# A change to a kernel

A Trainium2 kernel in Tile for eight cores. Each change is traced through the code before it is run; then its result is given, and at the end why.

## The inputs

From the reference program:

~~~python
D_MODEL = 1024
BATCH = 1
SEQ = 1024
DEPTH = 2
N_MIXERS = 2
N_SSD_LAYERS = (DEPTH + 1) // 2
N_CONV_LAYERS = DEPTH // 2
NORM_EPS = 1e-5
ADA_MODS = 6
SSD_EXPAND = 2
SSD_D_INNER = SSD_EXPAND * D_MODEL
SSD_HEAD_DIM = 64
SSD_N_HEADS = SSD_D_INNER // SSD_HEAD_DIM
SSD_N_GROUPS = 4
SSD_HEADS_PER_GROUP = SSD_N_HEADS // SSD_N_GROUPS
SSD_D_STATE = 128
SSD_CONV_K = 4
SSD_CHUNK = 128
SSD_CONV_DIM = SSD_D_INNER + 2 * SSD_N_GROUPS * SSD_D_STATE
SSD_IN_DIM = SSD_D_INNER + SSD_CONV_DIM + SSD_N_HEADS
DT_MIN = 1e-3
DT_MAX = 1e-1
SC_WIDTH = D_MODEL
SC_CONV_K = 3
D_FF = 4 * D_MODEL
kernel_name = "hybrid_ssd_shortconv_adaln_trunk"
~~~

The reference program's inputs, by name, type and shape, before any split over the cores:

~~~text
x: bfloat16 [1, 1024, 1024]
c: bfloat16 [1, 1024]
ada_w: bfloat16 [2, 1024, 6144]
ada_b: bfloat16 [2, 6144]
mix_norm_w: bfloat16 [2, 1024]
mlp_norm_w: bfloat16 [2, 1024]
mlp_up: bfloat16 [2, 1024, 4096]
mlp_down: bfloat16 [2, 4096, 1024]
ssd_in_w: bfloat16 [1, 1024, 5152]
ssd_conv_w: bfloat16 [1, 4, 3072]
ssd_conv_b: bfloat16 [1, 3072]
ssd_dt_bias: bfloat16 [1, 32]
ssd_A_log: bfloat16 [1, 32]
ssd_D: bfloat16 [1, 32]
ssd_norm_w: bfloat16 [1, 2048]
ssd_out_w: bfloat16 [1, 2048, 1024]
sc_in_w: bfloat16 [1, 1024, 3072]
sc_conv_w: bfloat16 [1, 3, 1024]
sc_out_w: bfloat16 [1, 1024, 1024]
final_norm_w: bfloat16 [1024]
~~~

## The kernel

This version passes the check below.

~~~python
import ml_dtypes
import numpy as np
import concourse.bass as bass
import concourse.tile as tile
from concourse import mybir
W8 = ("core_a", "core_b", "hbm")
BF = mybir.dt.bfloat16
F32 = mybir.dt.float32
ACT = mybir.ActivationFunctionType
OP = mybir.AluOpType
GROUPS = [list(range(8))]
NT = 256
NCH = 4
EPS = 1e-5
def input_shard_spec():
    return {
        "x": (None, None, W8),
        "mix_norm_w": (None, W8),
        "mlp_norm_w": (None, W8),
        "final_norm_w": (W8,),
        "mlp_up": (None, None, W8),
        "mlp_down": (None, W8, None),
        "ssd_norm_w": (None, W8),
        "ssd_out_w": (None, W8, None),
        "sc_conv_w": (None, None, W8),
        "sc_out_w": (None, W8, None),
    }
def kernel(tc, ins, outs):
    nc = tc.nc
    V, S, T, G = nc.vector, nc.scalar, nc.tensor, nc.gpsimd
    out = outs[0]
    eye = np.eye(128, dtype=np.float32)
    tri_np = np.triu(np.ones((128, 128), np.float32))
    consts_np = np.concatenate([eye, tri_np], axis=1).astype(ml_dtypes.bfloat16)
    sel_np = np.zeros((8, 8, 128), np.float32)
    for r in range(8):
        sel_np[r, 2 * (r // 2) : 2 * (r // 2) + 2, :] = 1.0
    sel_np = sel_np.reshape(64, 128).astype(ml_dtypes.bfloat16)
    consts_d = nc.inline_tensor(consts_np, name="consts_c")
    sel_d = nc.inline_tensor(sel_np, name="sel_c")
    pid = nc.partition_id()
    grp = pid // 2
    from contextlib import ExitStack
    with ExitStack() as st:
        pw = st.enter_context(tc.sbuf_pool(name="w", bufs=1))
        pk = st.enter_context(tc.sbuf_pool(name="wk", bufs=2))
        pp = st.enter_context(tc.psum_pool(name="ps", bufs=1))
        def mm_ps(name="mm"):
            return pp.tile([128, 512], F32, name=name, tag="mm", bufs=4)
        def st_ps(shape=(128, 512), dt=F32):
            return pp.tile(list(shape), dt, name="stp", tag="st", bufs=4)
        S.preload_act_table_set("natural_log_exp_and_others")
        consts = pw.tile([128, 256], BF, name="consts")
        ident, tri = consts[:, 0:128], consts[:, 128:256]
        prow = pw.tile([50, 128], BF, name="prow")
        xt = pw.tile([128, 8, 128], BF, name="xt")
        pb = pw.tile([128, 12], BF, name="pb")
        sel = pw.tile([8, 128], BF, name="sel")
        ada = [None] * 12
        w_in = pw.tile([128, 8, 772], BF, name="w_in")
        w_out = pw.tile([128, 2, 1024], BF, name="w_out")
        w_up = [pw.tile([128, 8, 512], BF, name=f"w_up{l}") for l in range(2)]
        w_dn = [pw.tile([128, 4, 1024], BF, name=f"w_dn{l}") for l in range(2)]
        w_sc = pw.tile([128, 8, 384], BF, name="w_sc")
        w_so = pw.tile([128, 1024], BF, name="w_so")
        def load_ada(l, m):
            ada[6 * l + m] = pw.tile([128, 8, 128], BF, name="ada", bufs=6)
            return nc.sync.dma_start(
                out=ada[6 * l + m][:],
                in_=ins["ada_w"][l, :, bass.ds(pid * 128 + 1024 * m, 128)].rearrange(
                    "(k p) f -> p k f", p=128
                ),
            )
        D = nc.scalar.dma_start
        D(out=consts[:], in_=consts_d[:, :])
        D(out=xt[:], in_=ins["x"][0].rearrange("(k p) f -> p k f", p=128))
        D(out=prow[42:50, :], in_=ins["c"][0].rearrange("(k p) -> k p", p=128))
        D(out=prow[12:14, :], in_=ins["mix_norm_w"][:, :])
        D(out=prow[14:16, :], in_=ins["mlp_norm_w"][:, :])
        D(out=prow[16:17, :], in_=ins["final_norm_w"][:].rearrange("(o f) -> o f", o=1))
        D(out=prow[17:19, :], in_=ins["ssd_norm_w"][0].rearrange("(o f) -> o f", f=128))
        D(out=prow[39:42, :], in_=ins["sc_conv_w"][0])
        DS = nc.sync.dma_start
        DS(
            out=prow[0:12, :],
            in_=ins["ada_b"].rearrange("l (m d) -> (l m) d", d=1024)[:, bass.ds(pid * 128, 128)],
        )
        load_ada(0, 1)
        load_ada(0, 0)
        cb = ins["ssd_conv_b"]
        DS(out=prow[19:21, :], in_=cb[0, bass.ds(pid * 256, 256)].rearrange("(o f) -> o f", f=128))
        cbc = cb[0, 2048:3072].rearrange("(t d) -> t d", d=512)
        DS(out=prow[21:23, :], in_=cbc[:, bass.ds(grp * 128, 128)])
        cw = ins["ssd_conv_w"][0]
        for k in range(4):
            DS(
                out=prow[23 + 2 * k : 25 + 2 * k, :],
                in_=cw[k, bass.ds(pid * 256, 256)].rearrange("(o f) -> o f", f=128),
            )
            DS(
                out=prow[31 + 2 * k : 33 + 2 * k, :],
                in_=cw[k, 2048:3072].rearrange("(t d) -> t d", d=512)[:, bass.ds(grp * 128, 128)],
            )
        for i, nm in enumerate(("ssd_dt_bias", "ssd_A_log", "ssd_D")):
            DS(
                out=pb[:, 4 * i : 4 * i + 4],
                in_=ins[nm][0, bass.ds(pid * 4, 4)].partition_broadcast(128),
            )
        DS(out=sel[:], in_=sel_d[bass.ds(pid * 8, 8), :])
        wi = ins["ssd_in_w"][0].rearrange("(k p) f -> p k f", p=128)
        DS(out=w_in[:, :, 256:512], in_=wi[:, :, bass.ds(pid * 256 + 2048, 256)])
        DS(out=w_in[:, :, 512:640], in_=wi[:, :, bass.ds(grp * 128 + 4096, 128)])
        DS(out=w_in[:, :, 640:768], in_=wi[:, :, bass.ds(grp * 128 + 4608, 128)])
        DS(out=w_in[:, :, 768:772], in_=wi[:, :, bass.ds(pid * 4 + 5120, 4)])
        DS(out=w_in[:, :, 0:256], in_=wi[:, :, bass.ds(pid * 256, 256)])
        late = []
        late.append(DS(out=w_out[:], in_=ins["ssd_out_w"][0].rearrange("(k p) f -> p k f", p=128)))
        late.append(load_ada(0, 2))
        late.append(load_ada(0, 4))
        late.append(load_ada(0, 3))
        late.append(DS(out=w_up[0][:], in_=ins["mlp_up"][0].rearrange("(k p) f -> p k f", p=128)))
        late.append(DS(out=w_dn[0][:], in_=ins["mlp_down"][0].rearrange("(k p) f -> p k f", p=128)))
        late.append(load_ada(0, 5))
        late2 = []
        late2.append(load_ada(1, 1))
        late2.append(load_ada(1, 0))
        wsc = ins["sc_in_w"][0].rearrange("(k p) f -> p k f", p=128)
        for j in range(3):
            late2.append(
                DS(out=w_sc[:, :, 128 * j : 128 * j + 128], in_=wsc[:, :, bass.ds(pid * 128 + 1024 * j, 128)])
            )
        late2.append(DS(out=w_so[:], in_=ins["sc_out_w"][0]))
        for m in (2, 4, 3):
            late2.append(load_ada(1, m))
        late2.append(DS(out=w_up[1][:], in_=ins["mlp_up"][1].rearrange("(k p) f -> p k f", p=128)))
        late2.append(DS(out=w_dn[1][:], in_=ins["mlp_down"][1].rearrange("(k p) f -> p k f", p=128)))
        late2.append(load_ada(1, 5))
        ones = pw.tile([128, 128], BF, name="ones")
        V.memset(ones[:], 1.0)
        epst = pw.tile([128, 1], F32, name="epst")
        V.memset(epst[:], EPS)
        xres = [pw.tile([128, NT], F32, name=f"xres{c}") for c in range(NCH)]
        for c in range(NCH):
            ps = st_ps((128, NT), BF)
            for t in range(2):
                T.transpose(ps[:, 128 * t : 128 * t + 128], xt[:, 2 * c + t, :], ident)
            V.tensor_copy(xres[c][:], ps[:])
        P = pw.tile([128, 50], F32, name="P")
        psp = st_ps((128, 50), BF)
        T.transpose(psp[:, 0:50], prow[0:50, :], ident[0:50, 0:50])
        V.tensor_copy(P[:], psp[:])
        csil = pw.tile([128, 8], BF, name="csil")
        ce = pw.tile([128, 8], F32, name="ce")
        S.activation(ce[:], P[:, 42:50], ACT.Exp, scale=-1.0)
        V.tensor_scalar_min(ce[:], ce[:], 1e18)
        S.activation(ce[:], ce[:], ACT.Ln, bias=1.0)
        S.activation(ce[:], ce[:], ACT.Exp, scale=-1.0)
        V.tensor_tensor(csil[:], ce[:], P[:, 42:50], OP.mult)
        mod = pw.tile([128, 12], F32, name="mod")
        aff = pw.tile([128, 4], F32, name="aff")
        def do_mod(l, m):
            i = 6 * l + m
            ps = st_ps((128, 1))
            for k in range(8):
                T.matmul(ps[:, 0:1], ada[i][:, k, :], csil[:, k : k + 1], start=k == 0, stop=k == 7)
            V.tensor_tensor(mod[:, i : i + 1], ps[:, 0:1], P[:, i : i + 1], OP.add)
            if m in (1, 4):
                j = 2 * l + (0 if m == 1 else 1)
                ncol = 12 + l if m == 1 else 14 + l
                V.scalar_tensor_tensor(
                    aff[:, j : j + 1], mod[:, i : i + 1], 1.0, P[:, ncol : ncol + 1], OP.add, OP.mult
                )
        recv = [None] * NCH
        part = [None] * NCH
        def bcast(cc, o, i, sem, **kw):
            n = cc.remote_dma_broadcast_einops(o, i, remote_sem=sem, **kw)
            cc.wait_inc(sem, n, acquire=[o])
        def reduce_residual(cc, sem, c, gcol):
            bcast(cc, recv[c][:], part[c][:], sem, rearrange="R P S F -> S P R F")
            t4 = pk.tile([128, 4, NT], BF, name="t4")
            V.tensor_tensor(t4[:], recv[c][:, 0:4, :], recv[c][:, 4:8, :], OP.add)
            t2 = pk.tile([128, 2, NT], BF, name="t2")
            V.tensor_tensor(t2[:], t4[:, 0:2, :], t4[:, 2:4, :], OP.add)
            t1 = pk.tile([128, NT], F32, name="t1")
            V.tensor_tensor(t1[:], t2[:, 0, :], t2[:, 1, :], OP.add)
            V.scalar_tensor_tensor(
                xres[c][:], t1[:], mod[:, gcol : gcol + 1], xres[c][:], OP.mult, OP.add
            )
        def row_stat(srcs, name):
            ps = st_ps((128, NT))
            for i, s in enumerate(srcs):
                T.matmul(ps[0:1, :], ones[:, 0:1], s, start=i == 0, stop=i == len(srcs) - 1)
            row = pk.tile([1, NT], BF, name="row_" + name)
            S.copy(row[:], ps[0:1, :])
            return row
        def rstd_from(stat, lhs, n):
            ps = st_ps((128, NT))
            T.matmul(ps[:], lhs, stat[:], start=True, stop=True)
            r = pk.tile([128, NT], F32, name="rstd")
            S.activation(r[:], ps[:], ACT.Ln, scale=1.0 / n, bias=epst[:])
            S.activation(r[:], r[:], ACT.Exp, scale=-0.5)
            return r
        def norm_stat(cc, sem, c, stat):
            xsq = pk.tile([128, NT], BF, name="xsq")
            S.activation(xsq[:], xres[c][:], ACT.Square)
            row = row_stat([xsq[:]], "n")
            bcast(cc, stat[:], row[:], sem, repeat="R p f -> S (R p) f")
            return rstd_from(stat, ones[0:8, :], 1024.0)
        def boundary(c, nb, gcol, j, shcol):
            stat = pk.tile([8, NT], BF, name=f"stat{c}", bufs=1)
            dst = pw.tile([128, 8, NT], BF, name="hT", tag="hT", bufs=6)
            first = gcol is None
            if not first:
                recv[c] = pw.tile([128, 8, NT], BF, name="recv", bufs=3)
            so = [stat[:], dst[:]] + ([] if first else [recv[c][:]])
            with tc.collective(
                replica_groups=GROUPS, shared_outs=so, sems=2 if first else 3, stream=c
            ) as cc:
                if not first:
                    reduce_residual(cc, cc.sems[2], c, gcol)
                r = norm_stat(cc, cc.sems[0], c, stat)
                t = pk.tile([128, NT], F32, name="ht")
                V.scalar_tensor_tensor(t[:], xres[c][:], aff[:, j : j + 1], r[:], OP.mult, OP.mult)
                hm = pk.tile([128, NT], BF, name=f"hm{c}", bufs=1)
                V.tensor_scalar_add(hm[:], t[:], mod[:, shcol : shcol + 1])
                bcast(cc, dst[:], hm[:], cc.sems[1], repeat="R P F -> S P R F")
            return dst
        def evict(i, dst, src):
            if i % 2 == 0:
                S.copy(dst, src)
            else:
                V.tensor_copy(dst, src)
        def out_proj(c, lhs, rhs, nk):
            part[c] = pw.tile([128, 8, NT], BF, name="part", bufs=3)
            for mp in range(4):
                ps = mm_ps()
                for mi in range(2):
                    m = 2 * mp + mi
                    for k in range(nk):
                        T.matmul(
                            ps[:, NT * mi : NT * mi + NT], lhs(k, m), rhs(k), start=k == 0, stop=k == nk - 1
                        )
                evict(mp, part[c][:, 2 * mp : 2 * mp + 2, :], ps[:].rearrange("p (a f) -> p a f", a=2))
        do_mod(0, 1)
        do_mod(0, 0)
        h0 = [boundary(c, 0, None, 0, 0) for c in range(NCH)]
        diag = pw.tile([128, 16, 128], BF, name="diag")
        for jt in range(4):
            for k in range(4):
                col = 23 + 2 * k + jt if jt < 2 else 31 + 2 * k + jt - 2
                V.tensor_scalar_mul(diag[:, 4 * jt + k, :], ident, P[:, col : col + 1])
        ncb = pw.tile([128, 4], F32, name="ncb")
        V.tensor_scalar_mul(ncb[:], P[:, 19:23], -1.0)
        Abc = pw.tile([128, 4], F32, name="Abc")
        S.activation(Abc[:], pb[:, 4:8], ACT.Exp)
        V.tensor_scalar_mul(Abc[:], Abc[:], -1.0)
        dtb = pw.tile([128, 4], F32, name="dtb")
        V.tensor_copy(dtb[:], pb[:, 0:4])
        dsk = pw.tile([128, 2], F32, name="dsk")
        V.tensor_copy(dsk[0:64, :], pb[0:64, 8:12].rearrange("p (t h) -> p t h", h=2)[:, :, 0])
        V.tensor_copy(dsk[64:128, :], pb[64:128, 8:12].rearrange("p (t h) -> p t h", h=2)[:, :, 1])
        for k in range(2):
            V.tensor_scalar_mul(w_out[:, k, :], w_out[:, k, :], P[:, 17 + k : 18 + k])
        xin = pw.tile([128, 4, 3 + 1024], BF, name="xin")
        V.memset(xin[:, :, 0:3], 0.0)
        Sst = pw.tile([128, 256], F32, name="Sst")
        V.memset(Sst[:], 0.0)
        Sbf = pk.tile([128, 256], BF, name="Sbf")
        V.memset(Sbf[:], 0.0)
        def silu_from_exp(e, n):
            V.tensor_scalar_min(e, e, 1e18)
            S.activation(e, e, ACT.Ln, bias=1.0)
            S.activation(e, e, ACT.Exp, scale=-1.0)
        def bc_mid(ap2, n):
            return ap2.unsqueeze(1).broadcast_to([ap2.shape[0], n, ap2.shape[1]])
        def bc_last(ap2, n):
            return ap2.unsqueeze(2).broadcast_to([ap2.shape[0], ap2.shape[1], n])
        def ssd_stage(c):
            nonlocal Sbf
            h = h0[c]
            t0 = 3 + NT * c
            for pr in range(2):
                ps = mm_ps()
                for mi in range(2):
                    jt = 2 * pr + mi
                    for k in range(8):
                        T.matmul(
                            ps[:, NT * mi : NT * mi + NT],
                            w_in[:, k, 256 + 128 * jt : 384 + 128 * jt],
                            h[:, k, :],
                            start=k == 0,
                            stop=k == 7,
                        )
                evict(pr, xin[:, 2 * pr : 2 * pr + 2, t0 : t0 + NT], ps[:].rearrange("p (a f) -> p a f", a=2))
            psd = st_ps((128, 2, 4))
            for sb in range(2):
                for k in range(8):
                    T.matmul(
                        psd[:, sb, :], h[:, k, 128 * sb : 128 * sb + 128], w_in[:, k, 768:772],
                        start=k == 0, stop=k == 7,
                    )
            dv = pk.tile([128, 2, 4], F32, name="dv")
            V.tensor_tensor(dv[:], psd[:], bc_mid(dtb[:], 2), OP.add)
            dn = pk.tile([128, 2, 4], F32, name="dn")
            V.scalar_tensor_tensor(dn[:], dv[:], -1.0, dv[:], OP.mult, OP.min)
            S.activation(dn[:], dn[:], ACT.Exp)
            S.activation(dn[:], dn[:], ACT.Ln, bias=1.0)
            dt = pk.tile([128, 2, 4], F32, name="dt")
            V.scalar_tensor_tensor(dt[:], dv[:], 0.0, dn[:], OP.max, OP.add)
            dA = pk.tile([128, 2, 4], F32, name="dA")
            V.tensor_tensor(dA[:], dt[:], bc_mid(Abc[:], 2), OP.mult)
            dAh = pk.tile([128, 2, 4], BF, name="dAh")
            V.tensor_copy(dAh[:], dA[:])
            dAl = pk.tile([128, 2, 4], BF, name="dAl")
            V.tensor_tensor(dAl[:], dA[:], dAh[:], OP.subtract)
            xc = pk.tile([128, 4, NT], BF, name="xc")
            ec = pk.tile([128, 4, NT], BF, name="ec")
            pcs = []
            for pr in range(2):
                ps = mm_ps("cv")
                for mi in range(2):
                    jt = 2 * pr + mi
                    for k in range(4):
                        T.matmul(
                            ps[:, NT * mi : NT * mi + NT],
                            diag[:, 4 * jt + k, :],
                            xin[:, jt, t0 - 3 + k : t0 - 3 + k + NT],
                            start=k == 0,
                            stop=k == 3,
                        )
                    S.activation(
                        ec[:, jt, :], ps[:, NT * mi : NT * mi + NT], ACT.Exp, scale=-1.0, bias=ncb[:, jt : jt + 1]
                    )
                e2 = ec[:, 2 * pr : 2 * pr + 2, :]
                silu_from_exp(e2, 2 * NT)
                for mi in range(2):
                    jt = 2 * pr + mi
                    V.scalar_tensor_tensor(
                        xc[:, jt, :], ps[:, NT * mi : NT * mi + NT], P[:, 19 + jt : 20 + jt], ec[:, jt, :],
                        OP.add, OP.mult,
                    )
            psz = mm_ps("z")
            for mi in range(2):
                for k in range(8):
                    T.matmul(
                        psz[:, NT * mi : NT * mi + NT], w_in[:, k, 128 * mi : 128 * mi + 128], h[:, k, :],
                        start=k == 0, stop=k == 7,
                    )
            ez = pk.tile([128, 2 * NT], BF, name="ez")
            S.activation(ez[:], psz[:], ACT.Exp, scale=-1.0)
            silu_from_exp(ez[:], 2 * NT)
            zs = pk.tile([128, 2, NT], BF, name="zs")
            V.tensor_tensor(zs[:].rearrange("p a f -> p (a f)"), psz[:], ez[:], OP.mult)
            u = pk.tile([128, 2, NT], BF, name="u")
            for sb in range(2):
                sl = slice(128 * sb, 128 * sb + 128)
                psA = st_ps((128, 4, 128))
                for hh in range(4):
                    for i, dd in enumerate((dAh, dAl)):
                        T.matmul(
                            psA[:, hh, :], dd[:, sb, hh : hh + 1].broadcast_to([128, 128]), tri,
                            start=i == 0, stop=i == 1,
                        )
                psc = st_ps((128, 512))
                for i, dd in enumerate((dAh, dAl)):
                    T.matmul(psc[:, 0:4], tri, dd[:, sb, :], start=i == 0, stop=i == 1)
                acs = pk.tile([128, 4], F32, name="acs")
                V.tensor_copy(acs[:], psc[:, 0:4])
                EA = pk.tile([128, 4, 128], BF, name="EA")
                S.activation(EA[:], psA[:], ACT.Exp)
                last = pk.tile([128, 4], F32, name="last")
                V.tensor_copy(last[:], psA[:, :, 127])
                seg = pk.tile([128, 4, 128], F32, name="seg")
                for hh in range(4):
                    V.tensor_scalar(seg[:, hh, :], psA[:, hh, :], acs[:, hh : hh + 1], 0.0, OP.subtract, OP.min)
                L = pk.tile([128, 4, 128], BF, name="L")
                S.activation(L[:], seg[:], ACT.Exp)
                dec = pk.tile([128, 4], F32, name="dec")
                S.activation(dec[:], last[:], ACT.Exp)
                ds_ = pk.tile([128, 4], F32, name="ds_")
                V.tensor_tensor(ds_[:], last[:], acs[:], OP.subtract)
                S.activation(ds_[:], ds_[:], ACT.Exp)
                pst = st_ps((128, 3, 128), BF)
                for j in range(3):
                    T.transpose(pst[:, j, :], xc[:, j, sl], ident)
                X = pk.tile([128, 4, 64], BF, name="X")
                V.tensor_tensor(
                    X[:], pst[:, 0:2, :].rearrange("p t (h q) -> p (t h) q", h=2), bc_last(dt[:, sb, :], 64), OP.mult
                )
                Bt = pk.tile([128, 128], BF, name="Bt")
                S.copy(Bt[:], pst[:, 2, :])
                Xd = pk.tile([128, 4, 64], BF, name="Xd")
                V.tensor_tensor(Xd[:], X[:], bc_last(ds_[:], 64), OP.mult)
                pss = st_ps((128, 128))
                T.matmul(pss[:], xc[:, 2, sl], xc[:, 3, sl], start=True, stop=True)
                sc = pk.tile([128, 128], BF, name="sc")
                V.tensor_tensor(sc[:], pss[:], tri, OP.mult)
                M = pk.tile([128, 4, 128], BF, name="M")
                V.tensor_tensor(M[:], L[:], bc_mid(sc[:], 4), OP.mult)
                CE = pk.tile([128, 4, 128], BF, name="CE")
                V.tensor_tensor(CE[:], EA[:], bc_mid(xc[:, 3, sl], 4), OP.mult)
                psy = st_ps((128, 2, 128))
                for hh in range(4):
                    o = psy[64 * (hh % 2) : 64 * (hh % 2) + 64, hh // 2, :]
                    T.matmul(o, X[:, hh, :], M[:, hh, :], start=True, stop=False)
                    T.matmul(o, Sbf[:, 64 * hh : 64 * hh + 64], CE[:, hh, :], start=False, stop=True)
                for t in range(2):
                    V.scalar_tensor_tensor(
                        u[:, t, sl], xc[:, t, sl], dsk[:, t : t + 1], psy[:, t, :], OP.mult, OP.add
                    )
                if not (c == NCH - 1 and sb == 1):
                    psS = st_ps((128, 256))
                    T.matmul(psS[:], Bt[:], Xd[:].rearrange("p h q -> p (h q)"), start=True, stop=True)
                    s3 = Sst[:].rearrange("p (h q) -> p h q", h=4)
                    V.tensor_tensor(s3, s3, bc_last(dec[:], 64), OP.mult)
                    V.tensor_tensor(Sst[:], Sst[:], psS[:], OP.add)
                    Sbf = pk.tile([128, 256], BF, name="Sbf")
                    V.tensor_copy(Sbf[:], Sst[:])
            yg = pk.tile([128, 2, NT], BF, name="yg", bufs=1)
            V.tensor_tensor(yg[:], u[:], zs[:], OP.mult)
            ysq = pk.tile([128, 2, NT], BF, name="ysq", bufs=1)
            S.activation(ysq[:], yg[:], ACT.Square)
            gst = pk.tile([8, NT], BF, name=f"gst{c}", bufs=1)
            with tc.collective(replica_groups=GROUPS, shared_outs=[gst[:]], sems=1, stream=c) as cc:
                row = row_stat([ysq[:, 0, :], ysq[:, 1, :]], "g")
                bcast(cc, gst[:], row[:], cc.sems[0], repeat="R p f -> S (R p) f")
            r = rstd_from(gst, sel[:], 512.0)
            ygn = pk.tile([128, 2, NT], BF, name="ygn", bufs=1)
            V.tensor_tensor(ygn[:], yg[:], bc_mid(r[:], 2), OP.mult)
            out_proj(c, lambda k, m: w_out[:, k, 128 * m : 128 * m + 128], lambda k: ygn[:, k, :], 2)
        def mlp_stage(c, h, l):
            ru = pk.tile([128, 4, NT], BF, name="ru")
            for pr in range(2):
                ps = mm_ps()
                for mi in range(2):
                    m = 2 * pr + mi
                    for k in range(8):
                        T.matmul(
                            ps[:, NT * mi : NT * mi + NT], w_up[l][:, k, 128 * m : 128 * m + 128], h[:, k, :],
                            start=k == 0, stop=k == 7,
                        )
                S.activation(
                    ru[:, 2 * pr : 2 * pr + 2, :], ps[:].rearrange("p (a f) -> p a f", a=2), ACT.Relu
                )
                V.tensor_tensor(
                    ru[:, 2 * pr : 2 * pr + 2, :], ru[:, 2 * pr : 2 * pr + 2, :], ru[:, 2 * pr : 2 * pr + 2, :], OP.mult
                )
            out_proj(c, lambda k, m: w_dn[l][:, k, 128 * m : 128 * m + 128], lambda k: ru[:, k, :], 4)
        pin = pw.tile([128, 2 + 1024], BF, name="pin")
        V.memset(pin[:, 0:2], 0.0)
        def sc_stage(c, h):
            t0 = 2 + NT * c
            ps1 = mm_ps()
            ps2 = mm_ps()
            dsts = {1: ps1[:, 0:NT], 2: ps1[:, NT : 2 * NT], 0: ps2[:, 0:NT]}
            for m in (1, 2, 0):
                for k in range(8):
                    T.matmul(
                        dsts[m], w_sc[:, k, 128 * m : 128 * m + 128], h[:, k, :], start=k == 0, stop=k == 7
                    )
            cg = pk.tile([128, NT], BF, name="cg", bufs=1)
            S.copy(cg[:], dsts[1])
            V.tensor_tensor(pin[:, t0 : t0 + NT], dsts[2], cg[:], OP.mult)
            acc = pk.tile([128, NT], F32, name="acc", bufs=1)
            V.tensor_scalar_mul(acc[:], pin[:, t0 - 2 : t0 - 2 + NT], P[:, 39:40])
            V.scalar_tensor_tensor(acc[:], pin[:, t0 - 1 : t0 - 1 + NT], P[:, 40:41], acc[:], OP.mult, OP.add)
            V.scalar_tensor_tensor(acc[:], pin[:, t0 : t0 + NT], P[:, 41:42], acc[:], OP.mult, OP.add)
            ys = pk.tile([128, NT], BF, name="ys")
            V.tensor_tensor(ys[:], dsts[0], acc[:], OP.mult)
            out_proj(c, lambda k, m: w_so[:, 128 * m : 128 * m + 128], lambda k: ys[:], 1)
        def final_stage(c):
            stat = pk.tile([8, NT], BF, name=f"stat{c}", bufs=1)
            oall = pw.tile([128, 8, NT], BF, name="oall", tag="hT", bufs=6)
            recv[c] = pw.tile([128, 8, NT], BF, name="recv", bufs=3)
            oall4 = oall[:].rearrange("p a f -> p (a f)").rearrange("p (t r f) -> p t r f", t=2, r=8)
            with tc.collective(
                replica_groups=GROUPS, shared_outs=[stat[:], oall[:], recv[c][:]], sems=3, stream=c
            ) as cc:
                reduce_residual(cc, cc.sems[2], c, 11)
                r = norm_stat(cc, cc.sems[0], c, stat)
                fo = pk.tile([128, NT], BF, name="fo")
                V.scalar_tensor_tensor(fo[:], xres[c][:], P[:, 16:17], r[:], OP.mult, OP.mult)
                pso = st_ps((128, 2, 128), BF)
                for t in range(2):
                    T.transpose(pso[:, t, :], fo[:, 128 * t : 128 * t + 128], ident)
                om = pk.tile([128, 2, 128], BF, name=f"om{c}", bufs=1)
                V.tensor_copy(om[:], pso[:])
                bcast(cc, oall4, om[:], cc.sems[1], repeat="R p t f -> S p t R f")
            nc.sync.dma_start(
                out=out[0, NT * c : NT * c + NT, :].rearrange("(t p) d -> p t d", p=128),
                in_=oall[:].rearrange("p a f -> p (a f)").rearrange("p (t d) -> p t d", t=2),
            )
        for c in range(NCH):
            ssd_stage(c)
        for m in (2, 4, 3, 5):
            do_mod(0, m)
        h1 = [boundary(c, 1, 2, 1, 3) for c in range(NCH)]
        for c in range(NCH):
            mlp_stage(c, h1[c], 0)
        for m in (1, 0, 2, 4, 3, 5):
            do_mod(1, m)
        h2 = [boundary(c, 2, 5, 2, 6) for c in range(NCH)]
        for c in range(NCH):
            sc_stage(c, h2[c])
        h3 = [boundary(c, 3, 8, 3, 9) for c in range(NCH)]
        for c in range(NCH):
            mlp_stage(c, h3[c], 1)
        for c in range(NCH):
            final_stage(c)
~~~

## The check

Each version is built for the chip and then run in the instruction-level simulator with its race detector on. The run must end, and the outputs must be finite and agree with the reference within bounds. A version can fail by a data race, a semaphore race, a deadlock, NaN or inf, wrong values, a read of memory that it has not written, or a refusal by the build. The simulator fills memory that was never written with NaN and refuses most reads of bytes that still belong to an earlier tile. Tile gives a tile its slot at its first write; tiles of one tag take their slots in the order in which the code first writes them, while other ready work may be reordered; a deadlock over slots is found when the kernel is built. The race detector takes semaphore waits and drains, with what follows from them, as order. Queue order serves between TensorE's matmuls and transposes, except in the row-tile case below; on another engine it does not order a compute instruction's write after an earlier compute instruction's read, whatever the distance. It also counts as data races, when nothing orders them, two engines on one PSUM bank and 32-partition quadrant, reads included; two matmuls from different row tiles of one tiling mode into one bank and quadrant; and two Pool instructions in which different Q7 cores both read or both write the same 16 partitions, the cores being counted from each operand's start partition. A wait on an engine's compute instruction covers its earlier compute instructions. Most reads of SBUF or PSUM bytes last written under another tensor's name are refused, padding included.

## Change 1, to the kernel above

~~~diff
--- before.py
+++ after.py
@@ -46,13 +46,16 @@
         pk = st.enter_context(tc.sbuf_pool(name="wk", bufs=2))
         pp = st.enter_context(tc.psum_pool(name="ps", bufs=1))
         def mm_ps(name="mm"):
-            return pp.tile([128, 512], F32, name=name, tag="mm", bufs=4)
+            return pp.tile([128, 512], F32, name=name, tag="mm", bufs=3)
         def st_ps(shape=(128, 512), dt=F32):
-            return pp.tile(list(shape), dt, name="stp", tag="st", bufs=4)
+            return pp.tile(list(shape), dt, name="stp", tag="st", bufs=2)
+        def ssd_ps(shape=(128, 512), dt=F32):
+            return pp.tile(list(shape), dt, name="ssp", tag="ssd", bufs=3)
         S.preload_act_table_set("natural_log_exp_and_others")
         consts = pw.tile([128, 256], BF, name="consts")
         ident, tri = consts[:, 0:128], consts[:, 128:256]
         prow = pw.tile([50, 128], BF, name="prow")
+        prow2 = pw.tile([20, 128], BF, name="prow2")
         xt = pw.tile([128, 8, 128], BF, name="xt")
         pb = pw.tile([128, 12], BF, name="pb")
         sel = pw.tile([8, 128], BF, name="sel")
@@ -72,69 +75,67 @@
                 ),
             )
         D = nc.scalar.dma_start
+        DS = nc.sync.dma_start
+        DG = nc.gpsimd.dma_start
         D(out=consts[:], in_=consts_d[:, :])
+        D(out=prow[42:50, :], in_=ins["c"][0].rearrange("(k p) -> k p", p=128))
         D(out=xt[:], in_=ins["x"][0].rearrange("(k p) f -> p k f", p=128))
-        D(out=prow[42:50, :], in_=ins["c"][0].rearrange("(k p) -> k p", p=128))
         D(out=prow[12:14, :], in_=ins["mix_norm_w"][:, :])
-        D(out=prow[14:16, :], in_=ins["mlp_norm_w"][:, :])
-        D(out=prow[16:17, :], in_=ins["final_norm_w"][:].rearrange("(o f) -> o f", o=1))
-        D(out=prow[17:19, :], in_=ins["ssd_norm_w"][0].rearrange("(o f) -> o f", f=128))
-        D(out=prow[39:42, :], in_=ins["sc_conv_w"][0])
-        DS = nc.sync.dma_start
-        DS(
+        load_ada(0, 1)
+        load_ada(0, 0)
+        DG(
             out=prow[0:12, :],
             in_=ins["ada_b"].rearrange("l (m d) -> (l m) d", d=1024)[:, bass.ds(pid * 128, 128)],
         )
-        load_ada(0, 1)
-        load_ada(0, 0)
-        cb = ins["ssd_conv_b"]
-        DS(out=prow[19:21, :], in_=cb[0, bass.ds(pid * 256, 256)].rearrange("(o f) -> o f", f=128))
-        cbc = cb[0, 2048:3072].rearrange("(t d) -> t d", d=512)
-        DS(out=prow[21:23, :], in_=cbc[:, bass.ds(grp * 128, 128)])
-        cw = ins["ssd_conv_w"][0]
-        for k in range(4):
-            DS(
-                out=prow[23 + 2 * k : 25 + 2 * k, :],
-                in_=cw[k, bass.ds(pid * 256, 256)].rearrange("(o f) -> o f", f=128),
-            )
-            DS(
-                out=prow[31 + 2 * k : 33 + 2 * k, :],
-                in_=cw[k, 2048:3072].rearrange("(t d) -> t d", d=512)[:, bass.ds(grp * 128, 128)],
-            )
-        for i, nm in enumerate(("ssd_dt_bias", "ssd_A_log", "ssd_D")):
-            DS(
-                out=pb[:, 4 * i : 4 * i + 4],
-                in_=ins[nm][0, bass.ds(pid * 4, 4)].partition_broadcast(128),
-            )
-        DS(out=sel[:], in_=sel_d[bass.ds(pid * 8, 8), :])
+        DG(out=prow[14:16, :], in_=ins["mlp_norm_w"][:, :])
+        DG(out=prow[16:17, :], in_=ins["final_norm_w"][:].rearrange("(o f) -> o f", o=1))
+        DG(out=prow[17:19, :], in_=ins["ssd_norm_w"][0].rearrange("(o f) -> o f", f=128))
+        DG(out=prow[39:42, :], in_=ins["sc_conv_w"][0])
         wi = ins["ssd_in_w"][0].rearrange("(k p) f -> p k f", p=128)
         DS(out=w_in[:, :, 256:512], in_=wi[:, :, bass.ds(pid * 256 + 2048, 256)])
         DS(out=w_in[:, :, 512:640], in_=wi[:, :, bass.ds(grp * 128 + 4096, 128)])
         DS(out=w_in[:, :, 640:768], in_=wi[:, :, bass.ds(grp * 128 + 4608, 128)])
         DS(out=w_in[:, :, 768:772], in_=wi[:, :, bass.ds(pid * 4 + 5120, 4)])
         DS(out=w_in[:, :, 0:256], in_=wi[:, :, bass.ds(pid * 256, 256)])
-        late = []
-        late.append(DS(out=w_out[:], in_=ins["ssd_out_w"][0].rearrange("(k p) f -> p k f", p=128)))
-        late.append(load_ada(0, 2))
-        late.append(load_ada(0, 4))
-        late.append(load_ada(0, 3))
-        late.append(DS(out=w_up[0][:], in_=ins["mlp_up"][0].rearrange("(k p) f -> p k f", p=128)))
-        late.append(DS(out=w_dn[0][:], in_=ins["mlp_down"][0].rearrange("(k p) f -> p k f", p=128)))
-        late.append(load_ada(0, 5))
-        late2 = []
-        late2.append(load_ada(1, 1))
-        late2.append(load_ada(1, 0))
+        cb = ins["ssd_conv_b"]
+        D(out=prow2[0:2, :], in_=cb[0, bass.ds(pid * 256, 256)].rearrange("(o f) -> o f", f=128))
+        cbc = cb[0, 2048:3072].rearrange("(t d) -> t d", d=512)
+        D(out=prow2[2:4, :], in_=cbc[:, bass.ds(grp * 128, 128)])
+        cw = ins["ssd_conv_w"][0]
+        for k in range(4):
+            D(
+                out=prow2[4 + 2 * k : 6 + 2 * k, :],
+                in_=cw[k, bass.ds(pid * 256, 256)].rearrange("(o f) -> o f", f=128),
+            )
+            D(
+                out=prow2[12 + 2 * k : 14 + 2 * k, :],
+                in_=cw[k, 2048:3072].rearrange("(t d) -> t d", d=512)[:, bass.ds(grp * 128, 128)],
+            )
+        for i, nm in enumerate(("ssd_dt_bias", "ssd_A_log", "ssd_D")):
+            D(
+                out=pb[:, 4 * i : 4 * i + 4],
+                in_=ins[nm][0, bass.ds(pid * 4, 4)].partition_broadcast(128),
+            )
+        D(out=sel[:], in_=sel_d[bass.ds(pid * 8, 8), :])
         wsc = ins["sc_in_w"][0].rearrange("(k p) f -> p k f", p=128)
-        for j in range(3):
-            late2.append(
+        def load_sc():
+            return [
                 DS(out=w_sc[:, :, 128 * j : 128 * j + 128], in_=wsc[:, :, bass.ds(pid * 128 + 1024 * j, 128)])
-            )
-        late2.append(DS(out=w_so[:], in_=ins["sc_out_w"][0]))
-        for m in (2, 4, 3):
-            late2.append(load_ada(1, m))
-        late2.append(DS(out=w_up[1][:], in_=ins["mlp_up"][1].rearrange("(k p) f -> p k f", p=128)))
-        late2.append(DS(out=w_dn[1][:], in_=ins["mlp_down"][1].rearrange("(k p) f -> p k f", p=128)))
-        late2.append(load_ada(1, 5))
+                for j in range(3)
+            ] + [DS(out=w_so[:], in_=ins["sc_out_w"][0])]
+        def load_out():
+            return [DS(out=w_out[:], in_=ins["ssd_out_w"][0].rearrange("(k p) f -> p k f", p=128))]
+        def load_up(l):
+            return [DS(out=w_up[l][:], in_=ins["mlp_up"][l].rearrange("(k p) f -> p k f", p=128))]
+        def load_dn(l):
+            return [DS(out=w_dn[l][:], in_=ins["mlp_down"][l].rearrange("(k p) f -> p k f", p=128))]
+        def gate(loads, ins_):
+            for ld in loads:
+                tc.add_manual_dep(
+                    ld.ins, ins_.ins.name,
+                    mybir.DependencyInfo(mybir.DependencyClass.Sync, mybir.DependencyReason.DATA),
+                    reason="load order",
+                )
         ones = pw.tile([128, 128], BF, name="ones")
         V.memset(ones[:], 1.0)
         epst = pw.tile([128, 1], F32, name="epst")
@@ -244,13 +245,17 @@
         do_mod(0, 1)
         do_mod(0, 0)
         h0 = [boundary(c, 0, None, 0, 0) for c in range(NCH)]
+        P2 = pw.tile([128, 20], F32, name="P2")
+        psp2 = st_ps((128, 20), BF)
+        T.transpose(psp2[:, 0:20], prow2[0:20, :], ident[0:20, 0:20])
+        V.tensor_copy(P2[:], psp2[:])
         diag = pw.tile([128, 16, 128], BF, name="diag")
         for jt in range(4):
             for k in range(4):
-                col = 23 + 2 * k + jt if jt < 2 else 31 + 2 * k + jt - 2
-                V.tensor_scalar_mul(diag[:, 4 * jt + k, :], ident, P[:, col : col + 1])
+                col = 4 + 2 * k + jt if jt < 2 else 12 + 2 * k + jt - 2
+                V.tensor_scalar_mul(diag[:, 4 * jt + k, :], ident, P2[:, col : col + 1])
         ncb = pw.tile([128, 4], F32, name="ncb")
-        V.tensor_scalar_mul(ncb[:], P[:, 19:23], -1.0)
+        V.tensor_scalar_mul(ncb[:], P2[:, 0:4], -1.0)
         Abc = pw.tile([128, 4], F32, name="Abc")
         S.activation(Abc[:], pb[:, 4:8], ACT.Exp)
         V.tensor_scalar_mul(Abc[:], Abc[:], -1.0)
@@ -259,8 +264,9 @@
         dsk = pw.tile([128, 2], F32, name="dsk")
         V.tensor_copy(dsk[0:64, :], pb[0:64, 8:12].rearrange("p (t h) -> p t h", h=2)[:, :, 0])
         V.tensor_copy(dsk[64:128, :], pb[64:128, 8:12].rearrange("p (t h) -> p t h", h=2)[:, :, 1])
-        for k in range(2):
-            V.tensor_scalar_mul(w_out[:, k, :], w_out[:, k, :], P[:, 17 + k : 18 + k])
+        ddiag = pw.tile([128, 2, 128], BF, name="ddiag")
+        for t in range(2):
+            V.tensor_scalar_mul(ddiag[:, t, :], ident, dsk[:, t : t + 1])
         xin = pw.tile([128, 4, 3 + 1024], BF, name="xin")
         V.memset(xin[:, :, 0:3], 0.0)
         Sst = pw.tile([128, 256], F32, name="Sst")
@@ -275,23 +281,26 @@
             return ap2.unsqueeze(1).broadcast_to([ap2.shape[0], n, ap2.shape[1]])
         def bc_last(ap2, n):
             return ap2.unsqueeze(2).broadcast_to([ap2.shape[0], ap2.shape[1], n])
-        def ssd_stage(c):
-            nonlocal Sbf
+        xins = pw.tile([128, 2, 1024], BF, name="zbuf")
+        def proj_stage(c):
             h = h0[c]
             t0 = 3 + NT * c
-            for pr in range(2):
+            first = None
+            for pr in range(3):
                 ps = mm_ps()
                 for mi in range(2):
-                    jt = 2 * pr + mi
+                    col = 256 * ((pr + 1) % 3) + 128 * mi
                     for k in range(8):
-                        T.matmul(
-                            ps[:, NT * mi : NT * mi + NT],
-                            w_in[:, k, 256 + 128 * jt : 384 + 128 * jt],
-                            h[:, k, :],
-                            start=k == 0,
-                            stop=k == 7,
+                        m_ = T.matmul(
+                            ps[:, NT * mi : NT * mi + NT], w_in[:, k, col : col + 128], h[:, k, :],
+                            start=k == 0, stop=k == 7,
                         )
-                evict(pr, xin[:, 2 * pr : 2 * pr + 2, t0 : t0 + NT], ps[:].rearrange("p (a f) -> p a f", a=2))
+                        first = first or m_
+                src = ps[:].rearrange("p (a f) -> p a f", a=2)
+                if pr < 2:
+                    evict(pr, xin[:, 2 * pr : 2 * pr + 2, t0 : t0 + NT], src)
+                else:
+                    evict(c, xins[:, :, NT * c : NT * c + NT], src)
             psd = st_ps((128, 2, 4))
             for sb in range(2):
                 for k in range(8):
@@ -301,6 +310,10 @@
                     )
             dv = pk.tile([128, 2, 4], F32, name="dv")
             V.tensor_tensor(dv[:], psd[:], bc_mid(dtb[:], 2), OP.add)
+            return dv, first
+        def ssd_stage(c, dv):
+            nonlocal Sbf
+            t0 = 3 + NT * c
             dn = pk.tile([128, 2, 4], F32, name="dn")
             V.scalar_tensor_tensor(dn[:], dv[:], -1.0, dv[:], OP.mult, OP.min)
             S.activation(dn[:], dn[:], ACT.Exp)
@@ -336,32 +349,25 @@
                 for mi in range(2):
                     jt = 2 * pr + mi
                     V.scalar_tensor_tensor(
-                        xc[:, jt, :], ps[:, NT * mi : NT * mi + NT], P[:, 19 + jt : 20 + jt], ec[:, jt, :],
+                        xc[:, jt, :], ps[:, NT * mi : NT * mi + NT], P2[:, jt : jt + 1], ec[:, jt, :],
                         OP.add, OP.mult,
                     )
-            psz = mm_ps("z")
-            for mi in range(2):
-                for k in range(8):
-                    T.matmul(
-                        psz[:, NT * mi : NT * mi + NT], w_in[:, k, 128 * mi : 128 * mi + 128], h[:, k, :],
-                        start=k == 0, stop=k == 7,
-                    )
-            ez = pk.tile([128, 2 * NT], BF, name="ez")
-            S.activation(ez[:], psz[:], ACT.Exp, scale=-1.0)
-            silu_from_exp(ez[:], 2 * NT)
+            zin = xins[:, :, NT * c : NT * c + NT]
             zs = pk.tile([128, 2, NT], BF, name="zs")
-            V.tensor_tensor(zs[:].rearrange("p a f -> p (a f)"), psz[:], ez[:], OP.mult)
-            u = pk.tile([128, 2, NT], BF, name="u")
+            S.activation(zs[:], zin, ACT.Exp, scale=-1.0)
+            silu_from_exp(zs[:], 2 * NT)
+            V.tensor_tensor(zs[:], zin, zs[:], OP.mult)
+            yg = pk.tile([128, 2, NT], BF, name="yg")
             for sb in range(2):
                 sl = slice(128 * sb, 128 * sb + 128)
-                psA = st_ps((128, 4, 128))
+                psA = ssd_ps((128, 4, 128))
                 for hh in range(4):
                     for i, dd in enumerate((dAh, dAl)):
                         T.matmul(
                             psA[:, hh, :], dd[:, sb, hh : hh + 1].broadcast_to([128, 128]), tri,
                             start=i == 0, stop=i == 1,
                         )
-                psc = st_ps((128, 512))
+                psc = ssd_ps((128, 512))
                 for i, dd in enumerate((dAh, dAl)):
                     T.matmul(psc[:, 0:4], tri, dd[:, sb, :], start=i == 0, stop=i == 1)
                 acs = pk.tile([128, 4], F32, name="acs")
@@ -380,7 +386,7 @@
                 ds_ = pk.tile([128, 4], F32, name="ds_")
                 V.tensor_tensor(ds_[:], last[:], acs[:], OP.subtract)
                 S.activation(ds_[:], ds_[:], ACT.Exp)
-                pst = st_ps((128, 3, 128), BF)
+                pst = ssd_ps((128, 3, 128), BF)
                 for j in range(3):
                     T.transpose(pst[:, j, :], xc[:, j, sl], ident)
                 X = pk.tile([128, 4, 64], BF, name="X")
@@ -391,7 +397,7 @@
                 S.copy(Bt[:], pst[:, 2, :])
                 Xd = pk.tile([128, 4, 64], BF, name="Xd")
                 V.tensor_tensor(Xd[:], X[:], bc_last(ds_[:], 64), OP.mult)
-                pss = st_ps((128, 128))
+                pss = ssd_ps((128, 128))
                 T.matmul(pss[:], xc[:, 2, sl], xc[:, 3, sl], start=True, stop=True)
                 sc = pk.tile([128, 128], BF, name="sc")
                 V.tensor_tensor(sc[:], pss[:], tri, OP.mult)
@@ -399,25 +405,22 @@
                 V.tensor_tensor(M[:], L[:], bc_mid(sc[:], 4), OP.mult)
                 CE = pk.tile([128, 4, 128], BF, name="CE")
                 V.tensor_tensor(CE[:], EA[:], bc_mid(xc[:, 3, sl], 4), OP.mult)
-                psy = st_ps((128, 2, 128))
+                psy = ssd_ps((128, 2, 128))
                 for hh in range(4):
                     o = psy[64 * (hh % 2) : 64 * (hh % 2) + 64, hh // 2, :]
                     T.matmul(o, X[:, hh, :], M[:, hh, :], start=True, stop=False)
-                    T.matmul(o, Sbf[:, 64 * hh : 64 * hh + 64], CE[:, hh, :], start=False, stop=True)
+                    T.matmul(o, Sbf[:, 64 * hh : 64 * hh + 64], CE[:, hh, :], start=False, stop=False)
                 for t in range(2):
-                    V.scalar_tensor_tensor(
-                        u[:, t, sl], xc[:, t, sl], dsk[:, t : t + 1], psy[:, t, :], OP.mult, OP.add
-                    )
+                    T.matmul(psy[:, t, :], ddiag[:, t, :], xc[:, t, sl], start=False, stop=True)
+                V.tensor_tensor(yg[:, :, sl], psy[:], zs[:, :, sl], OP.mult)
                 if not (c == NCH - 1 and sb == 1):
-                    psS = st_ps((128, 256))
+                    psS = ssd_ps((128, 256))
                     T.matmul(psS[:], Bt[:], Xd[:].rearrange("p h q -> p (h q)"), start=True, stop=True)
                     s3 = Sst[:].rearrange("p (h q) -> p h q", h=4)
                     V.tensor_tensor(s3, s3, bc_last(dec[:], 64), OP.mult)
                     V.tensor_tensor(Sst[:], Sst[:], psS[:], OP.add)
                     Sbf = pk.tile([128, 256], BF, name="Sbf")
                     V.tensor_copy(Sbf[:], Sst[:])
-            yg = pk.tile([128, 2, NT], BF, name="yg", bufs=1)
-            V.tensor_tensor(yg[:], u[:], zs[:], OP.mult)
             ysq = pk.tile([128, 2, NT], BF, name="ysq", bufs=1)
             S.activation(ysq[:], yg[:], ACT.Square)
             gst = pk.tile([8, NT], BF, name=f"gst{c}", bufs=1)
@@ -435,7 +438,7 @@
                 for mi in range(2):
                     m = 2 * pr + mi
                     for k in range(8):
-                        T.matmul(
+                        m_ = T.matmul(
                             ps[:, NT * mi : NT * mi + NT], w_up[l][:, k, 128 * m : 128 * m + 128], h[:, k, :],
                             start=k == 0, stop=k == 7,
                         )
@@ -446,6 +449,7 @@
                     ru[:, 2 * pr : 2 * pr + 2, :], ru[:, 2 * pr : 2 * pr + 2, :], ru[:, 2 * pr : 2 * pr + 2, :], OP.mult
                 )
             out_proj(c, lambda k, m: w_dn[l][:, k, 128 * m : 128 * m + 128], lambda k: ru[:, k, :], 4)
+            return m_
         pin = pw.tile([128, 2 + 1024], BF, name="pin")
         V.memset(pin[:, 0:2], 0.0)
         def sc_stage(c, h):
@@ -490,20 +494,56 @@
                 out=out[0, NT * c : NT * c + NT, :].rearrange("(t p) d -> p t d", p=128),
                 in_=oall[:].rearrange("p a f -> p (a f)").rearrange("p (t d) -> p t d", t=2),
             )
-        for c in range(NCH):
-            ssd_stage(c)
+        dvs, first = [None] * NCH, [None] * NCH
+        h1, h2, h3 = [None] * NCH, [None] * NCH, [None] * NCH
+        def proj(c):
+            dvs[c], first[c] = proj_stage(c)
+        proj(0)
+        gate(load_out(), first[0])
+        for k in range(2):
+            V.tensor_scalar_mul(w_out[:, k, :], w_out[:, k, :], P[:, 17 + k : 18 + k])
+        proj(1)
+        ssd_stage(0, dvs[0])
+        gate([load_ada(0, 2), load_ada(0, 4), load_ada(0, 3)], first[1])
+        for m in (2, 4, 3):
+            do_mod(0, m)
+        h1[0] = boundary(0, 1, 2, 1, 3)
+        proj(2)
+        gate(load_up(0) + load_dn(0), first[2])
+        ssd_stage(1, dvs[1])
+        h1[1] = boundary(1, 1, 2, 1, 3)
+        proj(3)
+        mlp_stage(0, h1[0], 0)
+        gate([load_ada(0, 5), load_ada(1, 1), load_ada(1, 0)] + load_sc(), first[3])
+        for m in (5, 7, 6):
+            do_mod(m // 6, m % 6)
+        ssd_stage(2, dvs[2])
+        h1[2] = boundary(2, 1, 2, 1, 3)
+        mlp_stage(1, h1[1], 0)
+        h2[0] = boundary(0, 2, 5, 2, 6)
+        ssd_stage(3, dvs[3])
+        h1[3] = boundary(3, 1, 2, 1, 3)
+        h2[1] = boundary(1, 2, 5, 2, 6)
+        m2 = mlp_stage(2, h1[2], 0)
+        gate([load_ada(1, m) for m in (2, 4, 3)] + load_up(1) + load_dn(1) + [load_ada(1, 5)], m2)
         for m in (2, 4, 3, 5):
-            do_mod(0, m)
-        h1 = [boundary(c, 1, 2, 1, 3) for c in range(NCH)]
-        for c in range(NCH):
-            mlp_stage(c, h1[c], 0)
-        for m in (1, 0, 2, 4, 3, 5):
             do_mod(1, m)
-        h2 = [boundary(c, 2, 5, 2, 6) for c in range(NCH)]
-        for c in range(NCH):
-            sc_stage(c, h2[c])
-        h3 = [boundary(c, 3, 8, 3, 9) for c in range(NCH)]
-        for c in range(NCH):
-            mlp_stage(c, h3[c], 1)
-        for c in range(NCH):
-            final_stage(c)
+        h2[2] = boundary(2, 2, 5, 2, 6)
+        sc_stage(0, h2[0])
+        mlp_stage(3, h1[3], 0)
+        h3[0] = boundary(0, 3, 8, 3, 9)
+        h2[3] = boundary(3, 2, 5, 2, 6)
+        sc_stage(1, h2[1])
+        h3[1] = boundary(1, 3, 8, 3, 9)
+        sc_stage(2, h2[2])
+        h3[2] = boundary(2, 3, 8, 3, 9)
+        mlp_stage(0, h3[0], 1)
+        sc_stage(3, h2[3])
+        h3[3] = boundary(3, 3, 8, 3, 9)
+        final_stage(0)
+        mlp_stage(1, h3[1], 1)
+        final_stage(1)
+        mlp_stage(2, h3[2], 1)
+        final_stage(2)
+        mlp_stage(3, h3[3], 1)
+        final_stage(3)
~~~

### Trace

1. The hunks in order.
 - PSUM tags: "mm" goes from 4 to 3 slots, "st" from 4 to 2, and a new tag "ssd" has 3. New SBUF tile `prow2` [20,128].
 - Loads: several move to `nc.gpsimd.dma_start`. The `ssd_conv_b` and `ssd_conv_w` rows move from `prow` rows 19 to 38 into `prow2` rows 0 to 19. The late weight loads become functions, and `gate` adds manual dependencies.
 - Preparation: `P2` is transposed from `prow2`; `diag` and `ncb` read `P2`; `ddiag` is new; the scaling of `w_out` moves later.
 - The SSD stage splits into `proj_stage` and `ssd_stage`. z is kept in `xins` [128,2,1024]; `zs` is computed in place; `u` and `ez` go.
 - `psy` gains two `ddiag` matmuls, and `yg` is written straight from `psy`.
 - `mlp_stage` returns its last up-projection matmul. The driver interleaves the stages.

2. PSUM count: 3 + 2 + 3 = 8 slots, each at most one 2 KiB bank; `psA` is 4·128·4 = 2048 bytes. Eight banks exist, so it fits.
 Can "ssd" starve? The order per sub-block is psA, psc, pst, pss, psy, psS. psA's readers EA, last and seg need only acs from psc; psc is read only by acs; pst is read by X and Bt. Each release depends only on earlier work. Closed.

3. The `prow` rows. The writes that remain are `prow[42:50, :]`, `prow[12:14, :]`, `prow[0:12, :]`, `prow[14:16, :]`, `prow[16:17, :]`, `prow[17:19, :]` and `prow[39:42, :]`. Together they cover rows 0 to 18 and 39 to 49.
 The conv rows now go elsewhere: `prow2[0:2]`, `prow2[2:4]`, then for k=0 `[4:6]` and `[12:14]`, and for k=3 `[10:12]` and `[18:20]`. `prow2` is covered completely, 0 to 19.
 Rows 19 to 38 of `prow`, twenty of them, have no writer: no memset of `prow` exists and no other load names them.
 Who reads them? The diff does not touch `T.transpose(psp[:, 0:50], prow[0:50, :], ident[0:50, 0:50])`. That operand spans all 50 partitions, the twenty unwritten ones among them.

4. Does that read matter if columns 19 to 38 of `P` are never used? Later reads of `P` are 0 to 11, 12 to 15, 16, 17 to 18, 39 to 41 and 42 to 49, so none are in the gap.
 The fault does not need such a use: the transpose itself reads bytes never written, which the simulator has filled with NaN, and the next line reads its whole output. The next line, `V.tensor_copy(P[:], psp[:])`, reads all of `psp` and would carry the NaN into `P[:, 19:39]`. The Trainium skill describes a PE transpose as a matmul with the data as one operand and identity as the other; summed as products, NaN times zero would reach other columns too. Whichever way the data passes, the read of unwritten memory stands, on every schedule. It comes before `do_mod(0, 1)`, near the start.

5. `P2` itself: `prow2[0:20]` is complete. For jt=0, k=0 `col` is 4; for jt=1, k=3 it is 11; for jt=2, k=0 it is 12; for jt=3, k=3 it is 12+6+3−2 = 19. The rows match the loads. `ncb` uses 0 to 3. Closed.

6. The `psy` accumulation. For hh=0 the output is partitions 0-63, columns 0-127, with `start=True`, then an add. hh=1 is partitions 64-127, the same columns. hh=2 returns to partitions 0-63, columns 128-255, again `start=True`; hh=3 does so for 64-127.
 Afterwards `T.matmul(psy[:, t, :], ddiag[:, t, :], xc[:, t, sl], start=False, stop=True)` runs. Does t=0 add? The PSUM page of the Trainium skill says that a first matmul clears the written-bits of the whole 2 KiB bank on the quadrants it writes, not only of its own columns. hh=2 clears columns 0-127 of quadrants 0 and 1, and hh=3 those of quadrants 2 and 3. Those columns keep data with clear bits, so the t=0 matmul overwrites. For t=1 the bits were set by hh=2 and hh=3, so it adds.
 Heads 0 and 1 of each core thus keep only D·x and lose the scan output. A second fault, on a chip one of finite wrong values, met later; how far it moves the final output there depends on the data.

7. `proj_stage` columns: pr=0 gives 256, 384; pr=1 gives 512, 640; pr=2 gives `256 * (3 % 3)` = 0, 128. These match x, B/C and z in `w_in`. `xin` halves 0:2 and 2:4 are right, and `xins[:, :, NT*c:...]` is written for each c before `ssd_stage(c)` reads it. `zs` is legal in place: Exp into `zs`, Ln, Exp, then `zin` times `zs`, which Tile orders. Closed.

8. Slots over the new order. `dv` has 2: proj(2)'s follows `ssd_stage(0)`, proj(3)'s follows `ssd_stage(1)`. 
 hT has 6, with first writes h0_0..3, h1_0, h1_1, h1_2, h2_0, h1_3, h2_1, h2_2, h3_0, h2_3, and so on. h1_2 takes h0_0 (read by proj(0)); h2_0 takes h0_1; h2_1 takes h0_3 (proj(3)); h2_2 takes h1_0 (mlp 0); h3_0 takes h1_1; h2_3 takes h1_2 (mlp 2); the last, oall of chunk 3, takes h3_1. Every last reader is earlier in the code.
 `part` with 3: s2 takes s0, m1 takes s1, s3 takes m0, whose boundary h2[0] stands before `ssd_stage(3)`. `recv` is used inside each boundary. Closed.

9. `ada` with 6: (1,1) takes (0,1)'s slot and (1,0) takes (0,0)'s, both read by the first `do_mod` calls; (1,2) takes (0,2)'s, read before h1[0]. `for m in (5, 7, 6)` gives (0,5), (1,1), (1,0), loaded just above.

10. `gate(load_out(), first[0])`: the load waits for a projection matmul that does not need `w_out`, and the scaling follows the load in code. The other gates point to matmuls whose inputs precede. No cycle.

11. Forecast. The earliest and certain fault is the transpose of `prow[0:50, :]` with rows 19 to 38 unwritten. The cleared bits in `psy` would give wrong values on a chip. The NaN could be reported as NaN rather than as the read itself, yet the cause is the read of memory never written.

Verdict before the run: it reads memory that it has not written, or goes out of bounds (chance of passing: 3 in 100).

### Result

The version produced NaN or inf.

~~~text
concourse.bass_interp.WorkerFailure: Worker process crashed during simulation: 1 (exit code 1), 2 (exit code 1), 3 (exit code 1), 4 (exit code 1), 5 (exit code 1), 6 (exit code 1), 7 (exit code 1), 8 (exit code 1)
Worker 1 raised bass_rust.NonfiniteError: stp_182 has 2560 nan elements, 40%
(The other workers' errors are in this exception's `raised`, and on stderr.)
~~~

## Trying a fix

Steps 3 and 4 found this fault: `stp_182` is `psp`, whose 128 × 50 = 6400 elements contain 2560 = 128 × 20 NaN, 40%, in columns 19 to 38. A memset of `prow` supplies those rows without renumbering. Step 6's `psy` clearing is mended too.

~~~diff
--- before.py
+++ after.py
@@ -56,4 +56,5 @@
         ident, tri = consts[:, 0:128], consts[:, 128:256]
         prow = pw.tile([50, 128], BF, name="prow")
+        V.memset(prow[:], 0.0)
         prow2 = pw.tile([20, 128], BF, name="prow2")
         xt = pw.tile([128, 8, 128], BF, name="xt")
@@ -411,6 +412,9 @@
                     T.matmul(o, X[:, hh, :], M[:, hh, :], start=True, stop=False)
                     T.matmul(o, Sbf[:, 64 * hh : 64 * hh + 64], CE[:, hh, :], start=False, stop=False)
-                for t in range(2):
-                    T.matmul(psy[:, t, :], ddiag[:, t, :], xc[:, t, sl], start=False, stop=True)
+                    if hh % 2 == 1:
+                        T.matmul(
+                            psy[:, hh // 2, :], ddiag[:, hh // 2, :], xc[:, hh // 2, sl],
+                            start=False, stop=True,
+                        )
                 V.tensor_tensor(yg[:, :, sl], psy[:], zs[:, :, sl], OP.mult)
                 if not (c == NCH - 1 and sb == 1):
~~~

All 50 rows of `prow` are now written, and Tile orders the loads after the memset. Each `ddiag` matmul follows its own pair of heads, the first before `hh=2` clears the bank's bits in quadrants 0 and 1, so both halves accumulate. No tile is added. The remaining risk is a race or wrong value in the interleaved stages that the early NaN hid. Chance of passing: 82 in 100.

The patched version passed the check.

The pass bears out both hunks together; neither was run alone, and the patched version was not run on a chip. The memset gives every transposed row a writer, and the first `ddiag` matmul now precedes the next pair's clearing, so the patch mends both places. The memset fills only columns of `P` that no later line uses, so that hunk meets the check and changes no output; the `ddiag` hunk changes what the kernel computes. It makes the seven `prow` loads wait for a Vector memset, though the rows they fill need no zeros. Packing `prow` would avoid that wait.

## Why change 1 failed

The rule comes from the check: memory never written holds NaN, and once a transpose has moved it, the Vector copy that reads it is refused even where no later line uses the result. In the earlier kernel the loads of `prow` rows 19 to 38 protected the whole-range transpose.

The `psy` rule comes from the Trainium skill's PSUM page: a matmul that starts a group clears the written-bits of its bank in the quadrants it writes, so what must still be added to other columns there has to come first. Before the change V added the D term after the matmuls, so no matmul had to add to columns 0-127 once `hh=2` and `hh=3` had cleared their bits.

On a chip these twenty unused columns would hold leftover values, and only the checker objects to them.

The trace in hindsight. Step 3 decided it: "Rows 19 to 38 of `prow`, twenty of them, have no writer". The message words the outcome as NaN in the transposed tile, which step 11 allowed for. The result settles step 4's doubt that NaN "would reach other columns too": in the simulator it reached none. Step 10 guessed the direction of `tc.add_manual_dep`, which the printed code does not fix.

Step 6's second fault was never run by itself: the NaN stopped the first run before it, and the patched version mends both at once. By the PSUM rule above its recount of the written-bits holds. In the patched version the clearing by `hh=2` and `hh=3` meets finished columns, whose data stay while their bits are cleared.

To carry over. When loads are moved from a packed tile to another, list the rows still written and compare them with every whole-range read of the old tile, such as a transpose, even if the resulting columns are never used.
